# A change to a kernel

A Trainium2 kernel in raw Bass. Each change is traced through the code before it is run; then its result is given, and at the end why.

## The inputs

From the reference program:

~~~python
D_MODEL = 1024
BATCH = 1
SEQ = 256
DEPTH = 1
D_MIX = D_MODEL
HEAD_DIM = 64
SB_HEADS = 8
SB_WIDTH = SB_HEADS * HEAD_DIM
SG_HEADS = 8
SG_WIDTH = SG_HEADS * HEAD_DIM
D_IN = 3 * SB_WIDTH + 2 * SG_WIDTH
CHUNK = 128
Q_BLOCK = 128
N_GROUPS = 4
EXPERTS_PER_GROUP = 8
TOP_K = 2
D_EXPERT = 512
EPS = 1e-6
DA_HEADS = 4
DA_DIM = 64
NSA_HEADS = 8
NSA_GROUPS = 2
NSA_DIM = 64
NSA_CMP_BLOCK = 32
NSA_SEL_BLOCK = 64
NSA_TOPN = 16
NSA_WINDOW = 512
NSA_CMP_HIDDEN = 256
MEM_LEN = 256
CA_HEADS = 4
CA_DIM = 128
PEER_HEADS = 8
PEER_NKEYS = 128
PEER_EXPERTS = PEER_NKEYS * PEER_NKEYS
PEER_DKEY = 256
PEER_TOPK = 16
PEER_CHUNK = 128
DA_QK = DA_HEADS * 2 * DA_DIM
DA_V = DA_HEADS * 2 * DA_DIM
NSA_Q = NSA_HEADS * NSA_DIM
NSA_KV = 6 * NSA_GROUPS * NSA_DIM
NSA_G = NSA_HEADS * 3
IN_SIZES = (DA_QK, DA_QK, DA_V, NSA_Q, NSA_KV, NSA_G, D_MODEL, D_MODEL)
IN_TOTAL = DA_QK * 2 + DA_V + NSA_Q + NSA_KV + NSA_G + 2 * D_MODEL
_drawn_inputs = setup_inputs
def setup_inputs(seed=0):
    out = dict(first_inputs(seed))
    for name, value in second_inputs(seed + 1).items():
        if name != "x":
            out[name + "_2"] = value
    return out
def setup_inputs(seed=0):
    import zlib
    import numpy as np
    out = dict(_drawn_inputs(seed))
    spreads = {}
    factors = {'sg_norm_g': 4.612,
     'b_spatial': 3.265,
     'sb_out_norm_g': 3.105,
     'sg_out_norm_g': 3.976,
     'ffn_norm_g': 2.678,
     'b_router_group': 4.22,
     'b_router_expert': 4.327,
     'norm_mix_2': 4.17,
     'diff_subln_2': 5.756,
     'nsa_cmp_pos_2': 3.514,
     'nsa_ck_w1_2': 2.689,
     'nsa_ck_w2_2': 2.679,
     'norm_cross_2': 8.0,
     'norm_mem_2': 8.0,
     'norm_ffn_2': 45.961,
     'norm_final_2': 8.027}
    for name, (base, spread) in spreads.items():
        noise = np.random.default_rng([zlib.crc32(name.encode()), seed]).standard_normal(out[name].shape)
        drawn = base * np.exp(spread * noise) if base else spread * noise
        out[name] = __import__('jax').numpy.asarray(drawn.astype(out[name].dtype))
    for name, factor in factors.items():
        out[name] = (out[name] * factor).astype(out[name].dtype)
    return out
~~~

## The kernel

This version passes the check below. Parts that the changes do not touch are left out, as marked.

~~~python
from contextlib import ExitStack
import concourse.bass as bass
from concourse import mybir
F32 = mybir.dt.float32
F32R = mybir.dt.float32r
U32 = mybir.dt.uint32
ALU = mybir.AluOpType
ACT = mybir.ActivationFunctionType
AX = mybir.AxisListType.X
EPS = 1e-6
SLOTS = 64
D = 1024
NC_CONST = dict(ident=128, tri=128, neg=128, m01=128, negu=128, neg1=128, one=128, dist=384, cmpb=128, cmpv=16,
# ... lines 14 to 26 left out
    def at(self, name):
        return self.sem, self.value[name]
# ... lines 29 to 36 left out
    def at(self):
        return self.sem, self.count
class Bump:
    def __init__(self, t, lo, hi):
        self.t, self.at, self.hi = t, lo, hi
# ... lines 42 to 48 left out
def program(nc, x, const, small, rows, w_in, w_sp, w_out, w_r, w_gate, w_up, w_down, mem, w_in2, ck1, ck2,
            w_a, w_b, w_out2, w_cq, w_ckv, w_co, w_pq, subk, uv, gp, fin2, out):
    with ExitStack() as ctx:
# ... lines 52 to 60 left out
        AR = sb("AR", [128, 8 * 4096])
# ... lines 62 to 107 left out
        def piece(name, src, slot, half=None):
            ring_uses[slot] += 1
            loads[name] = (src, slot, half, (ring[slot], 16 * ring_uses[slot]))
# ... lines 111 to 117 left out
        for name, src, slot, half in (
# ... lines 119 to 124 left out
            piece(name, src, slot, half)
# ... lines 126 to 158 left out
        def three(pe, o, lh, ll, rh, rl, first, last):
            mm(pe, o, lh, rh, first, False)
# ... lines 161 to 217 left out
        rms = Steps(sem("rms"), ["half", "x", "vg", "mix", "ffn", "end1", "nmix", "o", "mem", "c0", "s0", "c1", "s1", "end2a", "end2b"])
        HALF = ST[:, 32:40]
        def rstd_pool(pool, mean_at, site, a, b):
            pool.wait_ge(*mean_at)
            pool.wait_ge(*rms.at("half"))
# ... lines 223 to 228 left out
        a_pe = Steps(sem("a_pe"), [*split_steps("turn"), *fours("q"), *fours("k"), "z0", "z1", "z2", *twos("v"), *twos("g"), *twos("u"),
                                   "sum0", "sum1", "sum2", "space", "pv", *split_steps("turn2"), "r00", "r01", "r10", "r11"])
# ... lines 231 to 234 left out
        a_dve = Steps(sem("a_dve"), ["ss", "mean", "xs1", "in0.0", "in0.1", *eights("x"), "in0.2", "in0.3", *split_steps("in1"),
# ... lines 236 to 238 left out
                                     "r00", "r01", "r10", "r11"])
# ... lines 240 to 251 left out
        def mixers_sp(sp):
# ... lines 253 to 265 left out
            for name, step in (("eu0", "k3"), ("out0", "v1"), ("out1", "g1"), ("eg0", "u1"), ("eu1", "turn2.3"), ("ed0", "r01"),
                               ("ed1", "r01"), ("eg1", "r11"), ("eg2", "r11")):
                sp.wait_ge(*a_pe.at(step))
                load_piece(sp, name, 2 if name in ("out0", "out1") else len(load_order))
        def mixers_pe(pe):
# ... lines 271 to 300 left out
            for b in range(3):
                for j in range(2):
                    t = mm(pe, P(2 * b + j), co["negu"], SPL[:, b * 1024 + j * 512:b * 1024 + (j + 1) * 512], False, b != 1)
                    if b == 1:
                        t = mm(pe, P(2 * b + j), co["neg1"], SPL[:, 2048 + j * 512:2048 + (j + 1) * 512], False, True)
# ... lines 306 to 459 left out
        def mixers_pool(pool):
            pool.memset(HALF, -0.5).then_inc(*rms.up("half"))
# ... lines 462 to 467 left out
        first = ["logit", "none", "group", "gmax", "gidx", "gidxf", "ghot", "gneg"]
        second = ["gone", "masked", "picked", "emax", "eidx", "eidxf", "eneg"]
        third = ["eone", "share", "hot0", "hot1", "hots", "chosen", "w0", "w1", "ws", "gates"]
# ... lines 471 to 473 left out
        m_dve_names = ["ss", "mean", "xs", *eights("nt"), *both(first), *both(second), *both(third), "rank0", "rank1",
# ... lines 475 to 484 left out
        m_dve_names += ["r00", "r01", "r10", "r11", "ss2", "mean2", "normed"]
# ... lines 486 to 633 left out
        def experts_act(act):
            act.wait_ge(*a_dve.at("r11"))
# ... lines 636 to 658 left out
        def route_dve(dve):
            steps = {
# ... lines 661 to 687 left out
                "w1": lambda tt: scaled(dve, OE[:, 1, tt, :], OE[:, 1, tt, :], M8[:, 0, tt, 1:2]),
# ... lines 689 to 693 left out
            order = [*first, *second, *third]
# ... lines 695 to 718 left out
        def experts_dve(dve):
            dve.wait_ge(*a_dve.at("r11"))
# ... lines 721 to 793 left out
        def rest_pe(pe):
            with overflowed(pe):
                pe.wait_ge(*m_dve.at("r11"))
# ... lines 797 to 830 left out
        def rest_dve(dve):
            with overflowed(dve):
# ... lines 833 to 839 left out
                dve.wait_ge(*m_dve.at("r11"))
# ... lines 841 to 845 left out
        def first_end_act(act):
            act.wait_ge(*m_dve.at("r11"))
            square_sum(act, H[:, 0, :], XS[:, 0, :], ST[:, 0:1]).then_inc(*m_act.up("sq2"))
        def first_end_dve(dve):
            dve.wait_ge(*m_dve.at("r11"))
# ... lines 851 to 878 left out
        for n in range(27):
# ... lines 880 to 895 left out
            for half in range(2):
                if half:
# ... lines 898 to 900 left out
                i = 2 * n + half
# ... lines 902 to 905 left out
                if half == 0:
# ... lines 907 to 976 left out
        def mixers2_pe(pe):
            pe.wait_ge(*m_dve.at("r11"))
# ... lines 979 to 1297 left out
                    k = n - 4
                    if k >= 0:
                        if k < 8 and k % 2:
                            dve.wait_ge(*b_dve.at(f"w{k - 1}"))
                        else:
                            dve.wait_ge(*b_pe.at(f"turn{k}"))
                    dve.wait_ge(*b_pe.at(f"score{n}"))
                    dve.scalar_tensor_tensor(s, co["dist"], slope, P(n % 2)[:, 0:384], ALU.mult, ALU.add).then_inc(*b_dve.up(f"dist{n}"))
                    dve.wait_ge(*b_dve.at(f"dist{n}"))
                    for tt, cs in tiles:
                        dve.tensor_reduce(bmx[:, n, tt:tt + 1], s[:, cs], AX, ALU.max, negate=True).then_inc(*b_dve.up(f"mx{n}.{tt}"))
                if n < 9:
                    piece_dve(2 * n)
                    piece_dve(2 * n + 1)
                elif n == 13:
                    dve.wait_ge(*b_act.at("osq1"))
                    mean(dve, ST[:, 16:24], 128).then_inc(*b_dve.up("omean"))
                elif n == 14:
                    dve.wait_ge(*rms.at("o"))
                    for tt in range(2):
                        v, o = (t.rearrange("p (h d) -> p h d", h=4) for t in (OA[:, tt, :], P(4 + tt)))
                        t = dve.tensor_tensor(v, o, bc(ST[:, 16 + 4 * tt:20 + 4 * tt].unsqueeze(2), [128, 4, 128]), ALU.mult)
                    t.then_inc(*b_dve.up("oa"))
                elif n == 16:
                    dve.wait_ge(*b_pe.at("oturn"))
                    for c in range(4):
                        t = dve.tensor_scalar(OAT[:, c, :], P(4 + c // 2)[:, (c % 2) * 256:(c % 2) * 256 + 256], sm["g_sub"], 0.8,
                                              ALU.mult, ALU.mult)
                    t.then_inc(*b_dve.up("oat"))
                if n - 1 in gate_highs:
                    low_quarters(dve, gate_highs[n - 1][0], b_act, b_dve, gate_highs[n - 1][1])
            dve.wait_ge(ld_mem, 16)
            square_sum_dve(dve, MM[:, 1, :], junk[:, 1, :], ST[:, 25:26]).then_inc(*b_dve.up("ssm"))
            dve.wait_ge(*b_act.at("sqm"))
            dve.wait_ge(*b_dve.at("ssm"))
            mean(dve, ST[:, 24:26], D).then_inc(*b_dve.up("meanm"))
            dve.wait_ge(*rms.at("mem"))
            for tt in range(2):
                t = scaled(dve, MM[:, tt, :], MM[:, tt, :], ST[:, 24 + tt:25 + tt])
            t.then_inc(*b_dve.up("mem"))
        def mixers2_pool(pool):
            rstd_pool(pool, m_dve.at("mean2"), "end1", 0, 2)
            rstd_pool(pool, b_dve.at("mean"), "nmix", 0, 2)
            pool.wait_ge(*b_act.at("kv3"))
            pool.memset(KP[:, 16:32, :], 0.0).then_inc(*b_pool.up("kp"))
            rstd_pool(pool, b_dve.at("omean"), "o", 16, 24)
            rstd_pool(pool, b_dve.at("meanm"), "mem", 24, 26)
        l_pe = Steps(sem("l_pe"), [*split_steps("turnm"), "a00", "b00", "a01", "b01", "k0", "k1", "tx0", "k2", "k3", "r00", "r10", "a10",
                                   "tz0", "b10", "cq0", "v0", "sc0", "v1", "pt0", "pv0", "w00", "w10", "a11", "b11", "tp0",
                                   "q00a", "q00b", "key00a", "q00c", "key00b", "tx1", "r01", "r11"])
        l_act = Steps(sem("l_act"), ["sig00", "sig01", *eights("m"), *split_steps("kv0"), "k0", "k1", "x0", "k2", "k3", "sig10", "sig11",
                                     *split_steps("kv1"), "z0", "sqc0", "cqt0", "v0", "soft0", "v1", "cpt0", "ot0", "p0", "sqs0",
                                     "qp00a", "qp00b", "s00a", "qp00c", "s00b", "x1", "exp0"])
# ... lines 1351 to 1361 stand in the diff
        p_dve_names = ["apart00", "apart01", "sub0", "gates0"]
        for n in range(1, 8):
            p_dve_names += [f"idx{n}", *(["apart7"] if n == 7 else []), f"sub{n}", f"gates{n}"]
        p_dve = Steps(sem("p_dve"), p_dve_names)
        ld_sk, ld_gp, ld_fin, st_out = sem("ld_sk"), sem("ld_gp"), sem("ld_fin"), sem("st_out")
        ckT = Wk[:, 1024:2048].rearrange("p (m t) -> p m t", m=4)
        CV = Wk[:, 3072:4096].rearrange("p (t n) -> p t n", t=2)
        XT = [Wk[:, at:at + 1024].rearrange("p (c t) -> p c t", c=8) for at in (4096, 5120)]
        SKS = Wk[:, 6144:8192].rearrange("p (a n) -> p a n", a=16)
        GROW, FIN = Wk[:, 8192:9216], Wk[:, 4096:4608]
        DG = Wk[:, 0:512].rearrange("p (k n) -> p k n", k=8)
        ID64 = Wk[:, 512:576]
        CA = Wk[:, 2048:2848].rearrange("p (a n) -> p a n", a=16)
        S = AR[:, 6 * 4096:7 * 4096].rearrange("p (a n) -> p a n", a=32)
        at7 = 7 * 4096
        JUNK = [AR[:, at7:at7 + 1024], AR[:, at7 + 1024:at7 + 2048]]
        CPT = [v.rearrange("p (m h n) -> p m h n", m=2, h=4) for v in JUNK]
        OT = AR[:, at7:at7 + 512].rearrange("p (h t) -> p h t", h=4)
        GC = AR[:, at7 + 512:at7 + 1024].rearrange("p (n j) -> p n j", j=16)
        CS4 = [AR[:, at7 + 2048 + 1024 * t:at7 + 3072 + 1024 * t].rearrange("p (h n) -> p h n", h=4) for t in range(2)]
        GA, GB = (AR[:, at7 + 2048 + 512 * k:at7 + 2560 + 512 * k].rearrange("p (n j) -> p n j", j=16) for k in range(2))
        FO = AR[:, 6 * 4096:6 * 4096 + 2048].rearrange("p (t d) -> p t d", t=2)
        JUNKE = AR[:, at7 + 3072:at7 + 4096]
        b0 = Bump(CO, 128, 2000)
        b1 = Bump(RW, 0, 2048)
        TS = b0(512, "p (a k) -> p a k", a=32)
        TF = b0(512, "p (a k) -> p a k", a=32)
        TIi = b0(512, "p (a k) -> p a k", a=32).bitcast(U32)
        IDX = b0(256).bitcast(U32)
        IDU, IDV = (b0(40).bitcast(U32) for _ in range(2))
        QP = b1(512, "p (m t) -> p m t", m=4)
        cqT = b1(512, "p (m t) -> p m t", m=4)
        BS = b1(256, "p (a k) -> p a k", a=16)
        BJ = b1(256, "p (a k) -> p a k", a=16).bitcast(U32)
        BG = b1(256, "p (a k) -> p a k", a=16)
        BF, ROW, I1, I2 = (b1(32) for _ in range(4))
        DF = b1(32, "p (h k) -> p h k", h=2)
        gs = b1(4, "p (k a) -> p k a", k=2)
        cmx, cden = b1(4), b1(4)
        csl = b1(1)
        GEL = b1(16)
        DT = sm["lam"]
        BGf = BG.rearrange("p a k -> p (a k)")
        tsv, tfv = (v.rearrange("p (t h c) k -> p t h c k", t=2, c=2) for v in (TS, TF))
        spans = ((0, 1), (1, 2), (2, 3), (3, 4), (4, 5), (5, 8), (8, 16))
        csc = float(128 ** -0.5)
        SGS = (SGA, SGB)
        def turn_half_pe(pe, src, banks, o):
            for c in range(8):
                t = tr(pe, P(banks[c // 4])[:, (c % 4) * 128:(c % 4) * 128 + 128], src[:, c::8])
            t.then_inc(*o)
        def turned_chunk(banks, c):
            return P(banks[c // 4])[:, (c % 4) * 128:(c % 4) * 128 + 128]
# ... lines 1415 to 1471 left out
        def keys_evac(act, ui, tt, bank, ms):
            m0, m1 = ms[0], ms[-1] + 1
            return act.activation(S[:, tt * 16 + 4 * ui + m0:tt * 16 + 4 * ui + m1, :],
# ... lines 1475 to 1481 left out
        def halves_sp(sp):
            for name, step in (("cq", "k3"), ("co", "k3"), ("pq0", "v1"), ("pq1", "b11")):
# ... lines 1484 to 1488 left out
        def halves_pe(pe):
# ... lines 1490 to 1534 left out
            branch_pe(pe, "b", 1, 1, 5).then_inc(*l_pe.up("b11"))
# ... lines 1536 to 1552 left out
            out_pe(pe, "o20", 1, 1).then_inc(*l_pe.up("r01"))
            out_pe(pe, "o21", 1, 2).then_inc(*l_pe.up("r11"))
# ... lines 1555 to 1601 left out
            queries_evac(act, 3, (3,)).then_inc(*l_act.up("qp00c"))
            act.wait_ge(*l_pe.at("key00b"))
            keys_evac(act, 0, 0, 2, (2, 3)).then_inc(*l_act.up("s00b"))
            act.wait_ge(*l_pe.at("tx1"))
            chunks_evac(act, 1, (0, 3), None, range(8)).then_inc(*l_act.up("x1"))
            exp_act(act, 0, l_act)
        def halves_dve(dve):
            turn_dve(dve, MX2, sm["g_mem"], l_act, l_dve, "m")
            def branch(tt, j, banks):
                cs = slice(j * 512, j * 512 + 512)
                dve.wait_ge(*l_act.at(f"sig{tt}1"))
                for v in range(2):
                    g, c = SGS[v], "ab"[v]
                    dve.wait_ge(*l_pe.at(f"{c}{tt}{j}"))
                    dve.tensor_tensor(g[:, tt, cs], g[:, tt, cs], P(banks[v]), ALU.mult).then_inc(*l_dve.up(f"s{c}{tt}{j}"))
                dve.wait_ge(*l_dve.at(f"sb{tt}{j}"))
                dve.tensor_tensor(SGA[:, tt, cs], SGA[:, tt, cs], SGB[:, tt, cs], ALU.add).then_inc(*l_dve.up(f"sx{tt}{j}"))
            branch(0, 0, (4, 6))
            low_quarters(dve, "kv0", l_act, l_dve)
            branch(0, 1, (5, 7))
            dve.wait_ge(*l_pe.at("tx0"))
            chunks_evac_dve(dve, 0, (2, 3), None, range(4, 8)).then_inc(*l_dve.up("x0"))
            low_quarters(dve, "kv1", l_act, l_dve)
            for j in range(2):
                dve.wait_ge(*l_pe.at(f"r{j}0"))
                added(dve, 0, j, 4 + j).then_inc(*l_dve.up(f"h0{j}"))
            dve.wait_ge(*l_pe.at("tz0"))
            chunks_evac_dve(dve, 0, (2, 3), sm["g_cross"], range(4, 8)).then_inc(*l_dve.up("z0"))
            dve.wait_ge(*l_act.at("sqc0"))
            mean(dve, ST[:, 40:41], D).then_inc(*l_dve.up("meanc0"))
            branch(1, 0, (6, 7))
            dve.wait_ge(*l_pe.at("sc0"))
            softmax_max_dve(dve, 0, (2, 3)).then_inc(*l_dve.up("max0"))
            dve.wait_ge(*rms.at("c0"))
            dve.wait_ge(*l_dve.at("max0"))
            softmax_neg_dve(dve, 0).then_inc(*l_dve.up("neg0"))
            dve.wait_ge(*l_act.at("soft0"))
            dve.reciprocal(cden, cden).then_inc(*l_dve.up("den0"))
            dve.wait_ge(*l_dve.at("den0"))
            softmax_scale_dve(dve, 0).then_inc(*l_dve.up("soft0"))
            for j, bank in ((0, 3), (1, 0)):
                dve.wait_ge(*l_pe.at(f"w{j}0"))
                added(dve, 0, j, bank).then_inc(*l_dve.up(f"w{j}0"))
            dve.wait_ge(*l_pe.at("tp0"))
            chunks_evac_dve(dve, 0, (1, 2), sm["g_peer"], range(4, 8)).then_inc(*l_dve.up("p0"))
            dve.wait_ge(*l_act.at("sqs0"))
            mean(dve, ST[:, 42:43], D).then_inc(*l_dve.up("means0"))
            branch(1, 1, (4, 5))
            dve.tensor_tensor(ID64, ident[:, 0:64], ident[:, 64:128], ALU.add).then_inc(*l_dve.up("id64"))
        def halves_pool(pool):
            rstd_pool(pool, l_dve.at("meanc0"), "c0", 40, 41)
            rstd_pool(pool, l_dve.at("means0"), "s0", 42, 43)
        dotted, diags, summed = sem("dotted"), sem("diags"), sem("summed")
# ... lines 1655 to 1662 stand in the diff
                slot, step = GROWS[g]
                free = [len(RING), len(RING) + 1] + free
                RING += two_of(slot)
                first_wait[g] = step
            place_of.append(free.pop(0))
            free.append(place_of[g])
        g_in = [sem(f"g_in{k}") for k in range(14)]
        uses, earlier, last = [], [], {}
        for g, k in enumerate(place_of):
            uses.append(place_of[:g + 1].count(k))
            earlier.append(last.get(k))
            last[k] = g
        SIZES = [2] * 124 + [1] * 8
        STARTS = [sum(SIZES[:b]) for b in range(len(SIZES) + 1)]
        def batch(b):
            return range(STARTS[b], STARTS[b + 1])
        APART = [*range(32), *range(248, 256)]
        g_second = [sem(f"g_second{k}") for k in range(14)]
        second_uses = [sum(1 for h in APART if h <= g and place_of[h] == place_of[g]) for g in range(256)]
        QUEUE = [(part, g) for g0 in range(0, 32, 2) for part in "uv" for g in (g0, g0 + 1)]
        QUEUE += [("uv", g) for g in range(32, 248)]
        QUEUE += [("u", g) for g in (248, 249, 250)]
        for g in range(248, 256):
            QUEUE += [("v", g)] + ([("u", g + 3)] if g + 3 < 256 else [])
        uv2 = uv.rearrange("e (t d) -> (e t) d", t=2)
        def sums_at(tt, r):
            return P((4 if tt == 0 else 0) + r)
        def unit_of(name):
            return int(name[-2]), int(name[-1])
        def peer_sp(sp):
            for name, step in (("pq2", k_pe.at("cq1")), ("pq3", k_pe.at("w1"))):
                sp.wait_ge(*step)
                load_piece(sp, name)
            sp.wait_ge(*k_pe.at("q30"))
            for j in range(2):
                sp.dma_start(FIN[64 * j:64 * j + 64, :], fin2[64 * j:64 * j + 64, 512 * j:512 * j + 512]).then_inc(ld_fin, 16)
            for t in range(2):
                for r in range(2):
                    sp.wait_ge(*e_dve.at(f"out{t}{r}"))
                    for j in range(2 if t == 0 else 1):
                        sp.dma_start(out_part(t, r, j), FO[64 * j:64 * j + 64, t, 512 * r:512 * r + 512]).then_inc(st_out, 16)
            sp.wait_ge(st_out, 128)
        def out_part(t, r, j):
            at = 128 * t + 64 * r
            return out[at:at + 64, 512 * j:512 * j + 512]
        def by_quarters(pe, tt, diag, rows, start, stop):
            for r in range(2):
                ps = slice(64 * r, 64 * r + 64)
                for j in range(2):
                    t = mm(pe, sums_at(tt, r)[64 * j:64 * j + 64, :], diag[ps, :], rows[ps, 512 * j:512 * j + 512], start, stop)
            return t
        def total_pe(pe, t):
            pe.wait_ge(*e_act.at(f"sq{t}"))
# ... lines 1716 to 1727 left out
        def chain_pe(pe, name):
            if name == "tz1":
                pe.wait_ge(*l_dve.at("h11"))
                turn_half_pe(pe, H[:, 1, :], (1, 2), k_pe.up("tz1"))
            elif name == "cq1":
                pe.wait_ge(*k_act.at("z1"))
                heads_pe(pe, "cq", 1, 0, range(4)).then_inc(*k_pe.up("cq1"))
            elif name == "sc1":
                pe.wait_ge(*k_act.at("cqt1"))
                scores_pe(pe, (1, 2)).then_inc(*k_pe.up("sc1"))
            elif name == "pt1":
                pe.wait_ge(*k_dve.at("soft1"))
                maps_turned_pe(pe, 1, (1, 2)).then_inc(*k_pe.up("pt1"))
            elif name == "pv1":
                pe.wait_ge(*k_act.at("cpt1"))
                memory_pe(pe, 1, 1).then_inc(*k_pe.up("pv1"))
            elif name == "w1":
                pe.wait_ge(*k_act.at("ot1"))
                cross_out_pe(pe, 0, 1)
                cross_out_pe(pe, 1, 2).then_inc(*k_pe.up("w1"))
            elif name == "tp1":
                pe.wait_ge(*k_dve.at("w1"))
                turn_half_pe(pe, H[:, 1, :], (1, 2), k_pe.up("tp1"))
            elif name[0] == "q":
                ui, tt = unit_of(name)
                if tt:
                    pe.wait_ge(*k_act.at("p1"))
                if name == "q10":
                    pe.wait_ge(*l_act.at("x1"))
                elif name == "q20":
                    pe.wait_ge(*k_act.at("cqt1"))
                else:
                    pe.wait_ge(*k_act.at({"q30": "qp20", "q01": "qp30"}.get(name, f"qp{ui - 1}1")))
                pe.wait_ge(*arrived(f"pq{ui}"))
                heads_pe(pe, f"pq{ui}", tt, 0, range(4)).then_inc(*k_pe.up(name))
            else:
                ui, tt = unit_of(name)
                pe.wait_ge(*k_act.at(f"qp{ui}{tt}"))
                if name != "key10":
                    pe.wait_ge(*k_act.at({"key20": "s10", "key30": "s20", "key01": "s30"}.get(name, f"s{ui - 1}1")))
                keys_pe(pe, ui, 3, range(4)).then_inc(*k_pe.up(name))
        def peer_pe(pe):
            pe.wait_ge(*l_dve.at("id64"))
            for b in range(len(SIZES)):
                add_rows_pe(pe, b)
                if b in CHAIN_PE:
                    chain_pe(pe, CHAIN_PE[b])
                if b == TOTAL_AT + 1:
# ... lines 1776 to 1798 left out
        def chain_act(act, name):
            if name == "z1":
                act.wait_ge(*k_pe.at("tz1"))
                chunks_evac(act, 1, (1, 2), sm["g_cross"], range(8))
                square_sum(act, H[:, 1, :], JUNK[1], ST[:, 41:42]).then_inc(*k_act.up("z1"))
            elif name == "cqt1":
                act.wait_ge(*k_pe.at("cq1"))
                act.activation(cqT, P(0).rearrange("p (m t) -> p m t", m=4), ACT.Copy).then_inc(*k_act.up("cqt1"))
            elif name == "soft1":
                act.wait_ge(*k_dve.at("neg1"))
                softmax_act(act, 1, (1, 2)).then_inc(*k_act.up("soft1"))
            elif name == "cpt1":
                act.wait_ge(*k_pe.at("pt1"))
                for m in range(2):
                    t = act.activation(CPT[1][:, m], P(1 + m).rearrange("p (h t) -> p h t", h=4), ACT.Copy)
                t.then_inc(*k_act.up("cpt1"))
            elif name == "ot1":
                act.wait_ge(*k_pe.at("pv1"))
                act.activation(OT, P(1).rearrange("p (h t) -> p h t", h=4), ACT.Copy).then_inc(*k_act.up("ot1"))
            elif name == "p1":
                act.wait_ge(*k_pe.at("tp1"))
                chunks_evac(act, 1, (1, 2), sm["g_peer"], range(8))
                square_sum(act, H[:, 1, :], JUNK[1], ST[:, 43:44]).then_inc(*k_act.up("p1"))
            elif name[0] == "q":
                ui, tt = unit_of(name)
                act.wait_ge(*k_pe.at(f"q{ui}{tt}"))
                queries_evac(act, 0, range(4)).then_inc(*k_act.up(name))
            else:
                ui, tt = unit_of(name)
                act.wait_ge(*k_pe.at(f"key{ui}{tt}"))
                if tt:
                    act.wait_ge(*rms.at("s1"))
                keys_evac(act, ui, tt, 3, range(4)).then_inc(*k_act.up(name))
        def squares_act(act, t):
            act.wait_ge(summed, 128 + 128 * t)
            for r in range(2):
                p = square_sum(act, sums_at(t, r), JUNKE[:, 512 * r:512 * r + 512], ST[:, 44 + 2 * t + r:45 + 2 * t + r])
            p.then_inc(*e_act.up(f"sq{t}"))
        def peer_act(act):
            act.wait_ge(*l_dve.at("id64"))
            for b in range(len(SIZES)):
                if b in DOTTED_AT_SUB[1:]:
                    exp_act(act, DOTTED_AT_SUB.index(b), p_act)
                weights_act(act, b)
                if b in CHAIN_ACT:
                    chain_act(act, CHAIN_ACT[b])
                if b == TOTAL_AT:
                    squares_act(act, 0)
            squares_act(act, 1)
            for r in range(2):
                act.wait_ge(*e_dve.at(f"out1{r}"))
                act.dma_start(out_part(1, r, 1), FO[64:128, 1, 512 * r:512 * r + 512]).then_inc(st_out, 16)
        def top16(dve, src, vals, idx, rws, between):
            for k in (0, 8):
                for a in rws:
                    t = dve.max(vals[:, a, k:k + 8], src[:, a, :])
                t.then_inc(*own.up())
                between(dve)
                dve.wait_ge(*own.at())
                for a in rws:
                    t = dve.max_index(idx[:, a, k:k + 8], vals[:, a, k:k + 8], src[:, a, :])
                t.then_inc(*own.up())
                dve.wait_ge(*own.at())
                if k == 0:
                    for a in rws:
                        t = dve.match_replace(src[:, a, :], vals[:, a, 0:8], src[:, a, :], -3e38)
                    t.then_inc(*own.up())
                    between(dve)
                    dve.wait_ge(*own.at())
        def nothing(dve):
            pass
        batches = Own(dotted)
        def dots(dve):
            b = batches.count
            if b == MEAN_AT:
                mean_dve(dve, 0)
            if STARTS[b] == 128:
                dve.wait_ge(*k_act.at("s31"))
                dve.wait_ge(*rms.at("s1"))
                tokens_dve(dve, 1)
            for g in batch(b):
                r = RING[place_of[g]][:, 0:1024]
                dve.wait_ge(g_in[place_of[g]], 16 * uses[g])
                t = dve.tensor_tensor_reduce(r, r, P(6 if g < 128 else 2, 2), 1.0, 0.0, ALU.mult, ALU.add, DT[:, g:g + 1])
# ... lines 1883 to 1891 stand in the diff
                mean(dve, ST[:, 41:42], D).then_inc(*k_dve.up("meanc1"))
            elif name == "neg1":
                dve.wait_ge(*k_pe.at("sc1"))
                softmax_max_dve(dve, 1, (1, 2)).then_inc(*own.up())
                dve.wait_ge(*rms.at("c1"))
                dve.wait_ge(*own.at())
                softmax_neg_dve(dve, 1).then_inc(*k_dve.up("neg1"))
            elif name == "soft1":
                dve.wait_ge(*k_act.at("soft1"))
                dve.reciprocal(cden, cden).then_inc(*own.up())
                dve.wait_ge(*own.at())
                softmax_scale_dve(dve, 1).then_inc(*k_dve.up("soft1"))
            elif name == "w1":
                dve.wait_ge(*k_pe.at("w1"))
                added(dve, 1, 0, 1)
                added(dve, 1, 1, 2).then_inc(*k_dve.up("w1"))
            elif name == "means1":
                dve.wait_ge(*k_act.at("p1"))
                mean(dve, ST[:, 43:44], D).then_inc(*k_dve.up("means1"))
        def tokens_dve(dve, tt):
            dve.scalar_tensor_tensor(P(6 if tt == 0 else 2, 2), H[:, tt, :], ST[:, 42 + tt:43 + tt], GROW, ALU.mult, ALU.mult).then_inc(
                *own.up())
            dve.wait_ge(*own.at())
        def group_of(v, n):
            tt, ui = n // 4, n % 4
# ... lines 1917 to 1923 stand in the diff
            bf, row, i1, i2, df = BF[:, ks], ROW[:, ks], I1[:, ks], I2[:, ks], DF[:, f:f + nh, :]
            ga, gb, gc = (v[:, ks, :] for v in (GA, GB, GC))
            four = lambda v: v.rearrange("p (h k) j -> p h k j", h=nh)
            at = 0
            cav = CA.rearrange("p (t h) k -> p t h k", t=2)[:, tt, hs, :]
            for s0, s1 in spans:
                nb = 16 // (s0 + 1)
                shape = [128, nh, s1 - s0, nb]
                dve.tensor_tensor(cav[:, :, at:at + (s1 - s0) * nb].rearrange("p h (a b) -> p h a b", b=nb),
                                  bc(tsv[:, tt, hs, 0, s0:s1].unsqueeze(3), shape),
# ... lines 1934 to 1945 stand in the diff
            dve.tensor_tensor(four(gb), four(ga), bc(df.unsqueeze(2), [128, nh, 16, 16]), ALU.mult)
            dve.tensor_tensor(gc, ga, bc(co["plen"].unsqueeze(1), [128, w, 16]), ALU.mult).then_inc(*own.up())
# ... lines 1948 to 1953 stand in the diff
            dve.tensor_tensor(gc, bc(row.unsqueeze(2), [128, w, 16]), bc(co["iota"][:, 0:16].unsqueeze(1), [128, w, 16]),
                              ALU.is_equal).then_inc(*own.up())
            dve.wait_ge(*own.at())
            dve.tensor_tensor(four(gc), four(gc), bc(tfv[:, tt, hs, 1, :].unsqueeze(2), [128, nh, 16, 16]), ALU.mult).then_inc(*own.up())
            dve.wait_ge(*own.at())
            dve.tensor_reduce(i2, gc, AX, ALU.add).then_inc(*own.up())
            dve.wait_ge(*own.at())
        def apart(dve, k0, at, w, name):
            dve.tensor_scalar(ROW[:, k0:k0 + w], I2[:, k0:k0 + w], 2.0, None, ALU.mult)
            dve.tensor_scalar(BF[:, k0:k0 + w], I2[:, k0:k0 + w], 2.0, 1.0, ALU.mult, ALU.add).then_inc(*own.up())
            dve.wait_ge(*own.at())
            dve.scalar_tensor_tensor(IDU[:, at:at + w], I1[:, k0:k0 + w], 256.0, ROW[:, k0:k0 + w], ALU.mult, ALU.add)
            dve.scalar_tensor_tensor(IDV[:, at:at + w], I1[:, k0:k0 + w], 256.0, BF[:, k0:k0 + w], ALU.mult, ALU.add).then_inc(
                *p_dve.up(name))
# ... lines 1968 to 1981 stand in the diff
            shifted(dve, n)
# ... lines 1983 to 1989 stand in the diff
            dve.wait_ge(*(l_act if n == 0 else p_act).at(f"exp{n}"))
            dve.tensor_reduce(gs[:, 0, :], v, AX, ALU.add).then_inc(*own.up())
            dve.wait_ge(*own.at())
# ... lines 1993 to 2001 stand in the diff
            dve.wait_ge(*e_pe.at(f"total{t}"))
            dve.tensor_scalar(ST[:, 44 + 2 * t:46 + 2 * t], P(6)[:, 2 * t:2 * t + 2], 1.0 / D, EPS, ALU.mult, ALU.add).then_inc(
                *e_dve.up(f"mean{t}"))
        def out_dve(dve, t):
            dve.wait_ge(*rms.at("end2" + "ab"[t]))
            for r in range(2):
                c = 44 + 2 * t + r
                dve.scalar_tensor_tensor(FO[:, t, 512 * r:512 * r + 512], sums_at(t, r), ST[:, c:c + 1], FIN, ALU.mult, ALU.mult).then_inc(
                    *e_dve.up(f"out{t}{r}"))
        def peer_dve(dve):
            select_first(dve, 0)
            dve.wait_ge(ld_gp, 16)
            dve.wait_ge(*rms.at("s0"))
            tokens_dve(dve, 0)
            select_first(dve, 1)
            shifted(dve, 0)
            for j in range(2):
                dve.wait_ge(*l_pe.at(f"r{j}1"))
                added(dve, 1, j, 1 + j).then_inc(*l_dve.up(f"h1{j}"))
                if j == 0:
                    dots(dve)
                    gates(dve, 0)
# ... lines 2024 to 2030 stand in the diff
            while batches.count < len(SIZES):
                dots(dve)
                if batches.count == SCALED_AT:
                    dve.wait_ge(ld_fin, 32)
                    out_dve(dve, 0)
            mean_dve(dve, 1)
            out_dve(dve, 1)
        def peer_pool(pool):
            for part, g in QUEUE:
                k = place_of[g]
                if part == "v":
                    c = g if g < 32 else g - 216
                    pool.indirect_dma_start(RING[k][:, 1024:2048], None, uv2, bass.IndirectOffsetOnAxis(ap=IDV[:, c:c + 1], axis=0)).then_inc(
                        g_second[k], 16)
                    continue
                if g in (0, 16):
                    pool.wait_ge(*p_dve.at(f"apart0{g // 16}"))
                elif g % 32 == 0:
# ... lines 2049 to 2057 stand in the diff
                if g in first_wait:
                    pool.wait_ge(*first_wait[g])
                if earlier[g] is not None:
                    pool.wait_ge(summed, earlier[g] + 1)
                if part == "u":
                    c = g if g < 32 else g - 216
                    pool.indirect_dma_start(RING[k][:, 0:1024], None, uv2, bass.IndirectOffsetOnAxis(ap=IDU[:, c:c + 1], axis=0)).then_inc(
                        g_in[k], 16)
                else:
                    pool.indirect_dma_start(RING[k], None, uv, bass.IndirectOffsetOnAxis(ap=IDX[:, g:g + 1], axis=0)).then_inc(g_in[k], 16)
            rstd_pool(pool, e_dve.at("mean1"), "end2b", 46, 48)
        with nc.Block() as block:
            @block.sync
            def _(sp):
                mixers_sp(sp)
                experts_sp(sp)
                rest_sp(sp)
                mixers2_sp(sp)
                halves_sp(sp)
                peer_sp(sp)
            @block.tensor
            def _(pe):
                mixers_pe(pe)
                experts_pe(pe)
                rest_pe(pe)
                mixers2_pe(pe)
                halves_pe(pe)
                peer_pe(pe)
            @block.scalar
            def _(act):
                mixers_act(act)
                experts_act(act)
                rest_act(act)
                first_end_act(act)
                mixers2_act(act)
                halves_act(act)
                peer_act(act)
            @block.vector
            def _(dve):
                mixers_dve(dve)
                experts_dve(dve)
                rest_dve(dve)
                first_end_dve(dve)
                mixers2_dve(dve)
                halves_dve(dve)
                peer_dve(dve)
            @block.gpsimd
            def _(pool):
                mixers_pool(pool)
                experts_pool(pool)
                mixers2_pool(pool)
                halves_pool(pool)
                peer_pool(pool)
def constants():
# ... lines 2112 to 2121 left out
    d["neg1"] = -np.ones((128, 128))
# ... lines 2123 to 2139 left out
    first = np.cumsum(count) - count
    d["pst"] = np.broadcast_to(first[None, :], (128, 16))
    d["plen"] = np.broadcast_to(np.diff(first, prepend=0)[None, :], (128, 16))
# ... lines 2143 to 2200 left out
~~~

## The check

Each version is built for the chip and then run in the instruction-level simulator with its race detector on. The run must end, and the outputs must be finite and agree with the reference within bounds. A version can fail by a data race, a semaphore race, a deadlock, NaN or inf, wrong values, a read of memory that it has not written, or a refusal by the build. The simulator fills memory that was never written with NaN and refuses most reads of bytes that still belong to an earlier tile.

## Change 1, to the kernel above

~~~diff
--- before.py
+++ after.py
@@ -1351,11 +1351,11 @@
         l_dve = Steps(sem("l_dve"), [*eights("m"), "sa00", "sb00", "sx00", *split_steps("kv0"), "sa01", "sb01", "sx01", "x0",
                                      *split_steps("kv1"), "h00", "h01", "z0", "meanc0", "sa10", "sb10", "sx10", "max0", "neg0", "den0",
                                      "soft0", "w00", "w10", "p0", "means0", "sa11", "sb11", "sx11", "id64", "h10", "h11"])
-        CHAIN_PE = {0: "q10", 1: "key10", 2: "tz1", 4: "cq1", 6: "sc1", 8: "q20", 9: "pt1", 10: "key20", 11: "pv1", 13: "w1", 15: "tp1",
-                    16: "q30", 18: "key30", 19: "q01", 21: "key01", 23: "q11", 25: "key11", 27: "q21", 29: "key21", 31: "q31", 33: "key31"}
-        CHAIN_ACT = {1: "qp10", 2: "s10", 3: "z1", 5: "cqt1", 7: "soft1", 9: "qp20", 10: "cpt1", 11: "s20", 12: "ot1", 16: "p1",
-                     17: "qp30", 19: "s30", 20: "qp01", 22: "s01", 24: "qp11", 26: "s11", 28: "qp21", 30: "s21", 32: "qp31", 34: "s31"}
-        CHAIN_DVE = {4: "meanc1", 7: "neg1", 8: "soft1", 14: "w1", 17: "means1"}
+        CHAIN_PE = {0: "q10", 1: "key10", 2: "tz1", 4: "cq1", 6: "sc1", 8: "q20", 10: "key20", 11: "pt1", 13: "pv1", 15: "w1", 17: "q30",
+                    18: "tp1", 19: "key30", 22: "q01", 24: "key01", 26: "q11", 28: "key11", 30: "q21", 32: "key21", 34: "q31", 36: "key31"}
+        CHAIN_ACT = {1: "qp10", 2: "s10", 4: "z1", 6: "cqt1", 9: "soft1", 10: "qp20", 11: "s20", 13: "cpt1", 15: "ot1", 19: "qp30",
+                     20: "p1", 21: "s30", 24: "qp01", 26: "s01", 28: "qp11", 30: "s11", 32: "qp21", 34: "s21", 36: "qp31", 38: "s31"}
+        CHAIN_DVE = {6: "meanc1", 9: "neg1", 11: "soft1", 18: "w1", 22: "means1"}
         k_pe, k_act = Steps(sem("k_pe"), CHAIN_PE.values()), Steps(sem("k_act"), CHAIN_ACT.values())
         k_dve = Steps(sem("k_dve"), CHAIN_DVE.values())
         p_act = Steps(sem("p_act"), [f"exp{n}" for n in range(1, 8)])
@@ -1655,8 +1655,8 @@
         def two_of(slot):
             v = AR[:, slot * 4096:slot * 4096 + 4096] if slot < 6 else XN[:, :]
             return [v[:, 0:2048], v[:, 2048:4096]]
-        GROWS = {0: (0, l_pe.at("b11")), 2: (3, l_pe.at("r01")), 4: (7, l_pe.at("r11")), 48: (5, k_pe.at("q01")), 58: (1, k_pe.at("q11")),
-                 68: (2, k_pe.at("q21")), 78: (4, k_pe.at("q31"))}
+        GROWS = {0: (0, l_pe.at("b11")), 2: (3, l_pe.at("r01")), 4: (7, l_pe.at("r11")), 54: (5, k_pe.at("q01")), 64: (1, k_pe.at("q11")),
+                 74: (2, k_pe.at("q21")), 84: (4, k_pe.at("q31"))}
         RING, place_of, free, first_wait = [], [], [], {}
         for g in range(256):
             if g in GROWS:
@@ -1883,9 +1883,6 @@
             t.then_inc(*batches.up())
             if b in CHAIN_DVE:
                 chain_dve(dve, CHAIN_DVE[b])
-        def dots_twice(dve):
-            dots(dve)
-            dots(dve)
         def chain_dve(dve, name):
             if name == "meanc1":
                 dve.wait_ge(*k_act.at("z1"))
@@ -1917,7 +1914,7 @@
             return v[:, tt * 8 + 2 * ui:tt * 8 + 2 * ui + 2, :]
         def keys_at(n):
             return k_act.at(f"s{n % 4}{n // 4}")
-        def pairs(dve, n, f, nh, early):
+        def pairs(dve, n, f, nh, first, second, third):
             tt, ui = n // 4, n % 4
             a0, h0, w = tt * 16 + 4 * ui + 2 * f, tt * 8 + 2 * ui + f, 16 * nh
             hs, ks = slice(2 * ui + f, 2 * ui + f + nh), slice(16 * f, 16 * f + w)
@@ -1934,12 +1931,13 @@
                                   bc(tsv[:, tt, hs, 1, 0:nb].unsqueeze(2), shape), ALU.add)
                 at += (s1 - s0) * nb
             dve.tensor_copy(TF[:, a0:a0 + 2 * nh, :], TIi[:, a0:a0 + 2 * nh, :]).then_inc(*own.up())
-            early(dve)
+            first(dve)
             dve.wait_ge(*own.at())
             dve.tensor_tensor(df[:, :, 1:16], tfv[:, tt, hs, 0, 1:16], tfv[:, tt, hs, 0, 0:15], ALU.subtract)
             dve.tensor_copy(df[:, :, 0:1], tfv[:, tt, hs, 0, 0:1])
             top16(dve, CA, BS, BJ, range(h0, h0 + nh), nothing)
             dve.tensor_copy(bf.rearrange("p (h k) -> p h k", h=nh), BJ[:, h0:h0 + nh, :]).then_inc(*own.up())
+            second(dve)
             dve.wait_ge(*own.at())
             dve.tensor_tensor(ga, bc(bf.unsqueeze(2), [128, w, 16]), bc(co["pst"].unsqueeze(1), [128, w, 16]), ALU.is_ge).then_inc(*own.up())
             dve.wait_ge(*own.at())
@@ -1948,6 +1946,7 @@
             dve.wait_ge(*own.at())
             dve.tensor_reduce(row, gc, AX, ALU.add).then_inc(*own.up())
             dve.tensor_reduce(i1, gb, AX, ALU.add)
+            third(dve)
             dve.wait_ge(*own.at())
             dve.tensor_tensor(row, bf, row, ALU.subtract).then_inc(*own.up())
             dve.wait_ge(*own.at())
@@ -1968,14 +1967,13 @@
         def shifted(dve, n):
             dve.tensor_tensor(group_of(BG, n), group_of(BS, n), bc(group_of(BS, n)[:, :, 0:1], [128, 2, 16]), ALU.subtract).then_inc(
                 *p_dve.up(f"sub{n}"))
-        def select(dve, n, early, late):
+        def select(dve, n):
             a0 = n // 4 * 16 + 4 * (n % 4)
             for half in range(2):
                 dve.wait_ge(*keys_at(n))
-                top16(dve, S, TS, TIi, [a0 + 2 * half, a0 + 2 * half + 1], (nothing, late)[half])
-                if half == 0:
-                    early(dve)
-            pairs(dve, n, 0, 2, early)
+                top16(dve, S, TS, TIi, [a0 + 2 * half, a0 + 2 * half + 1], dots if n > 1 else nothing)
+                dots(dve)
+            pairs(dve, n, 0, 2, dots, dots, dots if n == 1 else nothing)
             dve.scalar_tensor_tensor(IDX[:, 32 * n:32 * n + 32], I1, 128.0, I2, ALU.mult, ALU.add).then_inc(*p_dve.up(f"idx{n}"))
             if n == 7:
                 apart(dve, 24, 32, 8, "apart7")
@@ -1983,7 +1981,7 @@
         def select_first(dve, h):
             dve.wait_ge(*l_act.at("s00" + "ab"[h]))
             top16(dve, S, TS, TIi, [2 * h, 2 * h + 1], nothing)
-            pairs(dve, 0, h, 1, nothing)
+            pairs(dve, 0, h, 1, nothing, nothing, nothing)
             apart(dve, 16 * h, 16 * h, 16, f"apart0{h}")
         def gates(dve, n):
             v = group_of(BG, n)
@@ -1993,9 +1991,9 @@
             dve.reciprocal(gs[:, 1, :], gs[:, 0, :]).then_inc(*own.up())
             dve.wait_ge(*own.at())
             dve.tensor_tensor(v, v, bc(gs[:, 1, :].unsqueeze(2), [128, 2, 16]), ALU.mult).then_inc(*p_dve.up(f"gates{n}"))
-        CHOSEN_FROM = [0, 3, 12, 24, 40, 56, 72, 88]
-        DOTTED_AT_SUB = [0, 8, 22, 34, 50, 66, 82, 98]
-        TOTAL_AT, MEAN_AT, SCALED_AT, POWER_AT = 65, 76, 100, 190
+        CHOSEN_FROM = [0, 3, 14, 26, 42, 58, 74, 90]
+        DOTTED_AT_SUB = [0, 8, 24, 36, 52, 68, 84, 100]
+        TOTAL_AT, MEAN_AT, SCALED_AT, POWER_AT = 65, 76, 104, 190
         e_pe, e_act = Steps(sem("e_pe"), ["total0", "total1"]), Steps(sem("e_act"), ["sq0", "sq1"])
         e_dve = Steps(sem("e_dve"), [f"{k}{t}{r}" for t in range(2) for k, r in (("mean", ""), ("out", 0), ("out", 1))])
         def mean_dve(dve, t):
@@ -2024,7 +2022,7 @@
             for n in range(1, 8):
                 while batches.count < CHOSEN_FROM[n]:
                     dots(dve)
-                select(dve, n, dots if n == 1 else dots_twice, dots if n == 1 else dots_twice)
+                select(dve, n)
                 assert batches.count == DOTTED_AT_SUB[n], (n, batches.count)
                 dots(dve)
                 gates(dve, n)
@@ -2049,9 +2047,9 @@
                     pool.wait_ge(*p_dve.at(f"idx{g // 32}"))
                 if g == 248:
                     pool.wait_ge(*p_dve.at("apart7"))
-                if g == 16:
+                if g == 20:
                     rstd_pool(pool, k_dve.at("meanc1"), "c1", 41, 42)
-                if g == 44:
+                if g == 50:
                     rstd_pool(pool, k_dve.at("means1"), "s1", 43, 44)
                 if g == POWER_AT:
                     rstd_pool(pool, e_dve.at("mean0"), "end2a", 44, 46)
~~~

### Trace

**Step 1. The diff, hunk by hunk.**
- Chain tables: new batch numbers. In the PE order `key20` now precedes `pt1` and `q30` precedes `tp1`. In the ACT order `s20` precedes `cpt1` and `qp30` precedes `p1`. This touches k_pe, k_act, k_dve, banks 0 to 3, QP, CPT, OT and XT.
- `GROWS`: growth points move to g = 54, 64, 74, 84, with the same slots and steps.
- `dots_twice` is removed.
- `pairs` takes `first, second, third`, giving two new places for dots.
- `select` places its dots anew; `select_first` passes three `nothing`.
- `CHOSEN_FROM`, `DOTTED_AT_SUB` and `SCALED_AT` change.
- The call becomes `select(dve, n)`.
- Pool: rstd c1 moves to g 20 and rstd s1 to g 50.

**Step 2. Does the assertion hold?** `top16` calls `between` after the k=0 max, after match_replace and after the k=8 max: three calls. For n=1, both top16 calls get `nothing`, two plain dots follow the halves, and pairs adds three: 3 + 5 = 8. For n=2: (3+1)·2 + 2 = 10, and 14 + 10 = 24. For n=7: 90 + 10 = 100. The rest are 26→36, 42→52, 58→68, 74→84, all as in `DOTTED_AT_SUB`. Each `while` starts at or below its target (9 to 14, 25 to 26, 85 to 90).

**Step 3. Is `batches.count == SCALED_AT` still met?** After n=7 the count is 100, then 101 by the dots before gates. The final loop tests 102, 103, 104, so `out_dve(dve, 0)` runs once. The old value 100 would have been stepped over; 104 is not. FO covers S columns 0:2048, and the last S read is in select 7, before count 100. Its rms end2a comes from pool at g 190 after mean0 at batch 76; batch 103 needs g 207, so pool has passed that point.

**Step 4. Step names and semaphore values.** `Steps(sem("k_pe"), CHAIN_PE.values())` follows dict order, ascending in batch, and `peer_pe` increments in that order. The same holds for act and dve. All 21 PE names, 20 ACT names and 5 DVE names remain. The values move together with the increments.

**Step 5. Banks 1 and 2.** tz1 writes them; z1 reads; sc1 waits cqt1, later on ACT than z1. pt1 waits DVE soft1, which followed ACT soft1. pv1 waits cpt1, w1 waits ot1, tp1 waits DVE w1, and p1 waits tp1. key20 and q30, the moved items, use banks 3 and 0, so their swaps with pt1 and tp1 touch no common bank.

**Step 6. Banks 0 and 3, QP.** q20 waits cqt1, q30 waits qp20, q01 waits qp30. key20 waits s10 and qp20; key30 waits s20 and qp30. Could qp30 overwrite QP while key20 reads? ACT waits k_pe q30, and key20 (batch 10) is ahead of q30 (17) on PE; the Trainium skill's TensorE page has matmuls complete in program order. For qp01, key30 (19) is ahead of q01 (22).

**Step 7. Other SBUF areas.** p1 rewrites XT[1] and JUNK[1]: cq1 and pv1, their readers, complete before tp1. FIN lies over XT[0] at 4096:4608; SP waits q30, the last tt=0 query. CPT[1] is at7+1024:2048, OT at7:512, CS4[1] at7+3072:4096; GA and GB are at7+2048:3072 and GC at7+512:1024. Chain work inside pairs therefore misses the pair scratch.

**Step 8. The new calls in `pairs`.** After `tensor_copy(bf...)` with own.up, `second` may run batch 6 with `meanc1`; it writes ST 41 only. The following `dve.wait_ge(*own.at())` asks for the current count, so the copy is covered. `third` sits after `reduce i1`; the wait covers `row`, and i1 is read only after further own waits behind it. For n=2, first is batch 22 (means1) and second is 23. Batch 64 (`tokens_dve(1)`) falls in select 5: 58 to 61 in half 0, and 62, 63, 64 in half 1's three calls. It uses own between max and `own.at()`, which raises the count to wait for. Its s31 is on ACT at 38.

**Step 9. Deadlock: first chain.** Six places exist up to g 53, so dots(b) needs PE sums through about b−3. tz1@2 needs h11 (after dots 0). z1 on ACT@4, cq1@4, cqt1@6, meanc1 on DVE@6. Pool at g 20 waits meanc1, needing only g ≤ 13. neg1@9 needs c1: dots 9 needs g 19, and at u 20 `rstd_pool` precedes the `summed` wait, so nothing in between depends on neg1. sc1@6 is earlier. gates(1) waits exp1, issued by ACT before weights 8; ACT chains up to 7 need nothing later. soft1 ACT@9, DVE@11, pt1@11, cpt1@13, pv1@13, ot1@15, w1@15, DVE w1@18. dots 18 needs g 37, whose place was freed by sum of g 31, in PE batch 15 before the chain item.

**Step 10. Second chain.** q20@8, qp20@10, key20@10, s20@11: ACT's weights(10) precede its chain item, so PE's add_rows(10) is served first. q30@17 needs pq3, loaded after w1@15. tp1@18 follows DVE w1@18. qp30@19, key30@19, p1@20, s30@21, means1@22. Pool at g 50 waits means1, which needs g ≤ 45. q01@22, s01@26 with s1 from pool at 50; ACT 26 needs g 53, past that point. Growth waits: g 54 on q01@22, 64 on q11@26, 74 on q21@30, 84 on q31@34, each needing rows already issued. Selects 3, 4, 5 start at 26, 42, 58, after s30@21, s01@26, s11@30. No cycle appears.

**Step 11. Index and gate supply.** idx1 is ready at 8 (needed b 16), idx2 at 24 (b 32), idx3 at 36 (b 48), idx7 at 100 (b 112). Gates n follow one batch later, still ahead. Growth points are even, so no batch is split; places reach 14, matching `range(14)` for g_in and g_second.

**Step 12. Left out.** `weights_act`, `add_rows_pe` and `exp_act` are not shown; nothing printed ties them to the old numbers.

**Step 13. Weighing.** No fault was found. The riskiest new access is qp30's write of QP and p1's place after it; `act.wait_ge(*k_pe.at(f"q{ui}{tt}"))` closes the first and the wait on tp1 the second. The riskiest wait is neg1 on rms c1, closed by `if g == 20` preceding the `summed` wait. The forecast is a pass.

Verdict before the run: it passes the check (chance of passing: 91 in 100).

### Result

The version passed the check. It also gave the right result on a Trainium2 chip.

## Why change 1 passed

A near version deadlocked:

~~~text
DeadlockException: Deadlock detected!
simulate(): machine quiescent with 34 timeline(s) still parked — deadlock:
  core 0 I-10587: parked on SemWait { wait: SyncWait { sync_type: semaphore, id: 152, ant_name: Some("dotted"), wait_mode: sem_ge_imm, wait_value: Some(13), wait_reg: None }, receive_overhead_ns: 8 }
  core 0 I-13643: parked on SemWait { wait: SyncWait { sync_type: semaphore, id: 144, ant_name: Some("k_act"), wait_mode: sem_ge_imm, wait_value: Some(7), wait_reg: None }, receive_overhead_ns: 7 }
[cut]
~~~

From that version to this one:

~~~diff
--- before.py
+++ after.py
@@ -1354,5 +1354,5 @@
         CHAIN_PE = {0: "q10", 1: "key10", 2: "tz1", 4: "cq1", 6: "sc1", 8: "q20", 10: "key20", 11: "pt1", 13: "pv1", 15: "w1", 17: "q30",
                     18: "tp1", 19: "key30", 22: "q01", 24: "key01", 26: "q11", 28: "key11", 30: "q21", 32: "key21", 34: "q31", 36: "key31"}
-        CHAIN_ACT = {1: "qp10", 2: "s10", 4: "z1", 6: "cqt1", 9: "soft1", 10: "qp20", 12: "s20", 13: "cpt1", 15: "ot1", 19: "qp30",
+        CHAIN_ACT = {1: "qp10", 2: "s10", 4: "z1", 6: "cqt1", 9: "soft1", 10: "qp20", 11: "s20", 13: "cpt1", 15: "ot1", 19: "qp30",
                      20: "p1", 21: "s30", 24: "qp01", 26: "s01", 28: "qp11", 30: "s11", 32: "qp21", 34: "s21", 36: "qp31", 38: "s31"}
         CHAIN_DVE = {6: "meanc1", 9: "neg1", 11: "soft1", 18: "w1", 22: "means1"}
@@ -1992,7 +1992,7 @@
             dve.wait_ge(*own.at())
             dve.tensor_tensor(v, v, bc(gs[:, 1, :].unsqueeze(2), [128, 2, 16]), ALU.mult).then_inc(*p_dve.up(f"gates{n}"))
-        CHOSEN_FROM = [0, 3, 12, 24, 40, 56, 72, 88]
-        DOTTED_AT_SUB = [0, 8, 22, 34, 50, 66, 82, 98]
-        TOTAL_AT, MEAN_AT, SCALED_AT, POWER_AT = 65, 76, 100, 190
+        CHOSEN_FROM = [0, 3, 14, 26, 42, 58, 74, 90]
+        DOTTED_AT_SUB = [0, 8, 24, 36, 52, 68, 84, 100]
+        TOTAL_AT, MEAN_AT, SCALED_AT, POWER_AT = 65, 76, 104, 190
         e_pe, e_act = Steps(sem("e_pe"), ["total0", "total1"]), Steps(sem("e_act"), ["sq0", "sq1"])
         e_dve = Steps(sem("e_dve"), [f"{k}{t}{r}" for t in range(2) for k, r in (("mean", ""), ("out", 0), ("out", 1))])
~~~

The place that the near version got wrong is the start of `select(dve, 2)`. Its first instruction is `dve.wait_ge(*keys_at(n))`, which for n=2 names `s20`. The Activation engine issues `s20` at its batch 11, after `weights_act(act, b)`. Select 2 starts only once `while batches.count < CHOSEN_FROM[n]` has brought the count to 14, so the 12 dotted batches needed through batch 11 are already issued.

In the near version `s20` stood at batch 12 and `CHOSEN_FROM[2]` was 12. The Vector engine had issued batches 0 to 11, then waited for `s20`, the seventh name in `CHAIN_ACT`: this matches "k_act" with wait value 7. The Activation engine, in batch 12, needed 13 dotted batches before reaching `s20`: likely the parked wait on "dotted" with value 13. The body of `weights_act` is left out, but the message shows such a wait. Neither could move.

The rule comes from the code, confirmed by the message: a select starting at count c may wait only for keys issued at an Activation batch below c. By the code, either edit alone would break this cycle (not run). The kernel before the change had `11: "s20"` and start 12, exactly enough.

The trace in hindsight. The forecast was right. Step 10 came nearest to deciding it, but it compared only "Selects 3, 4, 5 start at 26, 42, 58" with their keys. The pair that the near version broke, select 2 at 14 against `s20` at 11, was never set side by side; step 10 treated `s20` only against the PE order. Selects 6 and 7, at 74 and 90, against `s21` at 34 and `s31` at 38, were not compared either, though they have room. Nor was select 1, at 3, against `s10` at 2: that pair is unchanged and exactly enough.

The counts 24, 36, 52, 68, 84, 100 and the 21, 20 and 5 names recount correctly. Steps 9 and 10 rested on the unseen bodies of `weights_act` and `add_rows_pe`, as step 12 partly admits. The pass settles their deadlock doubts for the simulator; the chip's result was also right.

To carry over. When interleaved batch schedules are renumbered, compare for every select the batch count at its first wait with the batch after which the awaited key is issued on the other engine; the key's batch must be strictly below that count if that engine first consumes the batch.
